# A change to a kernel

A Trainium2 kernel in raw Bass. Each change is traced through the code before it is run; then its result is given, and at the end why.

## The inputs

From the reference program:

~~~python
D_MODEL = 1024
BATCH = 1
SEQ = 256
DEPTH = 2
N_MIXERS = 2
N_ATTN_LAYERS = (DEPTH + 1) // 2
N_HGRN_LAYERS = DEPTH // 2
DILATED_GROUPS = ((128, 1), (512, 4), (2048, 16))
N_GROUPS = len(DILATED_GROUPS)
ATTN_HEADS = 8
ATTN_HEAD_DIM = D_MODEL // ATTN_HEADS
ATTN_WIDTH = ATTN_HEADS * ATTN_HEAD_DIM
NUM_BUCKETS = 32
MAX_DISTANCE = 2048
HGRN_HEADS = 8
HGRN_KDIM = 128
HGRN_VDIM = D_MODEL // HGRN_HEADS
HGRN_FWD = HGRN_HEADS * HGRN_KDIM
HGRN_CHUNK = 64
FFN_HIDDEN = ((8 * D_MODEL // 3 + 255) // 256) * 256
RMS_EPS = 1e-6
kernel_name = "hybrid_dilated_attn_hgrn2_swiglu_adaln"
_drawn_inputs = setup_inputs
def setup_inputs(seed: int = 0) -> dict:
    key = jax.random.key(seed)
    ks = jax.random.split(key, 20)
    f32 = jnp.float32
    def nrm(k, shape, fan_in, mult=1.0):
        return jax.random.normal(k, shape, f32) * (mult * fan_in ** -0.5)
    def gain(k, shape):
        return 1.0 + 0.05 * jax.random.normal(k, shape, f32)
    return {
        "x": jax.random.normal(ks[0], (BATCH, SEQ, D_MODEL), f32),
        "c": jax.random.normal(ks[1], (BATCH, D_MODEL), f32),
        "rel_bias": 0.5 * jax.random.normal(ks[2], (NUM_BUCKETS, N_GROUPS * ATTN_HEADS), f32),
        "ada_w": nrm(ks[3], (DEPTH, D_MODEL, 6 * D_MODEL), D_MODEL, 0.5),
        "ada_b": 0.02 * jax.random.normal(ks[4], (DEPTH, 6 * D_MODEL), f32),
        "norm_mix": gain(ks[5], (DEPTH, D_MODEL)),
        "norm_ffn": gain(ks[6], (DEPTH, D_MODEL)),
        "attn_w_qkv": nrm(ks[7], (N_ATTN_LAYERS, D_MODEL, N_GROUPS * 3 * ATTN_WIDTH), D_MODEL),
        "attn_w_out": nrm(ks[8], (N_ATTN_LAYERS, ATTN_WIDTH, D_MODEL), ATTN_WIDTH),
        "attn_q_gain": gain(ks[9], (N_ATTN_LAYERS, N_GROUPS, ATTN_HEAD_DIM)),
        "attn_k_gain": gain(ks[10], (N_ATTN_LAYERS, N_GROUPS, ATTN_HEAD_DIM)),
        "hgrn_w_in": nrm(ks[11], (N_HGRN_LAYERS, D_MODEL, 2 * HGRN_FWD + 2 * D_MODEL), D_MODEL),
        "hgrn_w_out": nrm(ks[12], (N_HGRN_LAYERS, D_MODEL, D_MODEL), D_MODEL),
        "hgrn_gnorm": gain(ks[13], (N_HGRN_LAYERS, HGRN_VDIM)),
        "hgrn_lower_bounds": jax.random.normal(ks[14], (DEPTH, HGRN_FWD), f32),
        "ffn_w1": nrm(ks[15], (DEPTH, D_MODEL, FFN_HIDDEN), D_MODEL),
        "ffn_w3": nrm(ks[16], (DEPTH, D_MODEL, FFN_HIDDEN), D_MODEL),
        "ffn_w2": nrm(ks[17], (DEPTH, FFN_HIDDEN, D_MODEL), FFN_HIDDEN),
    }
def setup_inputs(seed=0):
    import zlib
    import numpy as np
    out = dict(_drawn_inputs(seed))
    spreads = {}
    factors = {'norm_mix': 4.039,
     'attn_q_gain': 8.0,
     'attn_k_gain': 8.0,
     'hgrn_gnorm': 5.375,
     'hgrn_lower_bounds': 3.429,
     'norm_ffn': 3.932}
    for name, (base, spread) in spreads.items():
        noise = np.random.default_rng([zlib.crc32(name.encode()), seed]).standard_normal(out[name].shape)
        drawn = base * np.exp(spread * noise) if base else spread * noise
        out[name] = __import__('jax').numpy.asarray(drawn.astype(out[name].dtype))
    for name, factor in factors.items():
        out[name] = (out[name] * factor).astype(out[name].dtype)
    return out
~~~

## The kernel

This version passes the check below. Parts that the changes do not touch are left out, as marked.

~~~python
from contextlib import ExitStack
import numpy as np
import concourse.bass as bass
from concourse import mybir
ALU = mybir.AluOpType
ACT = mybir.ActivationFunctionType
AX_X = mybir.AxisListType.X
F32 = mybir.dt.float32
F32R = mybir.dt.float32r
I32 = mybir.dt.int32
P = 128
SEQ = 256
D = 1024
KC = D // P
T = SEQ // P
HEADS = 8
GROUPS = ((128, 1), (512, 4), (2048, 16))
NG = len(GROUPS)
BUCKETS = 32
MAX_DISTANCE = 2048
F = ((8 * D // 3 + 255) // 256) * 256
FC = 256
NF = F // FC
EPS = 1e-6
MASKED = -1e30
UNIT = 2048
RAW = 3
SPL = 3
AHEAD = 2
PAIRS = HEADS // 2
QU = 9
ADA_COLS = D
FIRST = 8
ADA_RING = 2
ADA_BLOCKS = 6 * D // ADA_COLS
ADA_LATE = 2 * KC + PAIRS * QU + 4
LEVELS = 8
PRODUCTS = LEVELS + 2
M_OUT0 = PAIRS * QU
M_FFN0 = M_OUT0 + 4
M_IN = M_FFN0 + 3 * NF
M_OUT1 = M_IN + 16
M_FFN1 = M_OUT1 + 4
UNITS = M_FFN1 + 3 * NF
def distance_table():
    table = np.zeros((NG * BUCKETS + NG, 2 * P + P - 1), np.float32)
    exact = BUCKETS // 2
    for g, (window, dil) in enumerate(GROUPS):
        for i in range(table.shape[1]):
            dist = 2 * P - 1 - i
            if dist < 0 or dist > window or dist % dil:
                table[NG * BUCKETS + g, i] = 1.0
                continue
            large = exact + int(np.log(max(dist, 1) / exact) / np.log(MAX_DISTANCE / exact) * (BUCKETS - exact))
            table[g * BUCKETS + (dist if dist < exact else min(large, BUCKETS - 1)), i] = 1.0
    return table
def mask_rows():
    rows = np.zeros((NG, NG * HEADS), np.float32)
    for g in range(NG):
        rows[g, g * HEADS:(g + 1) * HEADS] = MASKED
    return rows
def pair_masks():
    masks = [np.eye(P, dtype=np.int32)]
    s = np.arange(P)[:, None]
    for level in range(1, LEVELS):
        h = gh(level)
        t = np.arange(P).reshape(-1, 2, h)[:, 1].reshape(1, -1)
        masks.append(((s // (2 * h) == t // (2 * h)) & (s % (2 * h) < h)).astype(np.int32))
    return np.concatenate(masks, axis=1)
def gh(level):
    return 1 << (level - 1)
def hybrid_trunk(nc, a, out):
    TABLE = 2 * P + P - 1
    GH = NG * HEADS
    with ExitStack() as ctx:
        def sb(name, shape, dt=F32):
            return ctx.enter_context(nc.sbuf_tensor(name, shape, dt))
        def sem(name):
            return ctx.enter_context(nc.semaphore(name))
        bank = [ctx.enter_context(nc.psum_tensor(f"bank{i}", [P, 512], F32)) for i in range(8)]
        raw = sb("raw", [P, RAW, UNIT])
        whi = sb("whi", [P, SPL, UNIT], F32R)
        wlo = sb("wlo", [P, SPL, UNIT], F32R)
        ada_w = sb("ada_w", [P, ADA_RING, ADA_COLS])
        acc = sb("acc", [P, 2, ADA_COLS])
        x = sb("x", [P, T, D])
        hT_hi = sb("hT_hi", [P, KC, SEQ], F32R)
        hT_lo = sb("hT_lo", [P, KC, SEQ], F32R)
        oT_hi = sb("oT_hi", [P, KC, SEQ], F32R)
        oT_lo = sb("oT_lo", [P, KC, SEQ], F32R)
        gate = sb("gate", [P, 2, D])
        ident = sb("ident", [P, P])
        ones = sb("ones", [P, P])
        rows = sb("rows", [64, P])
        cols = sb("cols", [P, 64])
        cact = sb("cact", [P, KC])
        mod_a = sb("mod_a", [P, 2, 2, KC])
        mod_b = sb("mod_b", [P, 2, 2, KC])
        lb = sb("lb", [P, 2, KC])
        lbd = sb("lbd", [P, KC])
        small = sb("small", [P, 64])
        eps = sb("eps", [P, 1])
        late_gate = sb("late_gate", [P, D])
        arena = sb("arena", [P, 14336])
        def part(at, shape):
            v = arena[:, at:at + int(np.prod(shape))]
            if len(shape) > 1:
                names = "abcd"[:len(shape)]
                v = v.rearrange(f"p ({' '.join(names)}) -> p {' '.join(names)}",
                                **{k: n for k, n in zip(names, shape)})
            return v
# ... lines 112 to 135 left out
        Am = part(12288, [3, 512])
        sq = sb("sq", [P, T, 512])
        masks = sb("masks", [P, (LEVELS + 1) * P // 2], I32)
        def hidT(v, n):
            return v[:, 2 * (n % 2):2 * (n % 2) + 2, :]
        scratch = nc.dram_tensor("bias_rows", (GH, TABLE), F32, kind="Internal").ap()
        raw_in = [sem(f"raw_in{i}") for i in range(RAW)]
        ada_in = [sem(f"ada_in{i}") for i in range(ADA_RING)]
        first_in = [sem(f"first_in{i}") for i in range(FIRST)]
        bias_in = [sem(f"bias_in{i}") for i in range(2)]
        names = """x_in rows_in masks_in rel_in tab_out out_done
            rounded split pe_unit
            pool_setup
            cols_t cols_s cact_s lbd_s lb_s
# ... lines 150 to 156 left out
            r_nat r_tr r_tev r_fg r_k r_ln r_G r_D r_E r_q r_mm r_A r_zero r_X r_o r_oev r_osq r_ored r_oln r_orstd
            r_on r_otr r_ohi r_olo""".split()
        s = {n: sem(n) for n in names}
        block = ctx.enter_context(nc.Block())
        def cols_of(w, c0, n, k0, nk):
            return w.rearrange("(k p) n -> p k n", p=P)[:, k0:k0 + nk, c0:c0 + n]
        def pieces(m):
            if m < M_OUT0:
                pr, j = divmod(m, QU)
                w = a["attn_w_qkv"][0]
                col = lambda g, which: (3 * g + which) * D + pr * 256
                if j == 8:
                    return [(cols_of(w, col(2, 2), 256, 0, 8), 8, 0, 256)]
                k0 = 4 * (j % 2)
                left, right = ((j // 2, 0), (j // 2, 1)) if j < 6 else ((0, 2), (1, 2))
                return [(cols_of(w, col(*left), 256, k0, 4), 4, 0, 256), (cols_of(w, col(*right), 256, k0, 4), 4, 256, 256)]
            if M_IN <= m < M_OUT1:
                c, j = divmod(m - M_IN, 2)
                first = [1024, 0, 2048, 1536, 512, 2560, 3072, 3584][c]
                return [(cols_of(a["hgrn_w_in"][0], first, 512, 4 * j, 4), 4, 0, 512)]
            for base, w in ((M_OUT0, a["attn_w_out"][0]), (M_OUT1, a["hgrn_w_out"][0])):
                if base <= m < base + 4:
                    return [(cols_of(w, 0, 1024, 2 * (m - base), 2), 2, 0, 1024)]
            layer, r = (0, m - M_FFN0) if m < M_IN else (1, m - M_FFN1)
            kind, j = ffn_step(r)
            if kind == 2:
                return [(cols_of(a["ffn_w2"][layer], 0, 1024, 2 * j, 2), 2, 0, 1024)]
            return [(cols_of(a["ffn_w1"][layer], j * FC, FC, 4 * kind, 4), 4, 0, FC),
                    (cols_of(a["ffn_w3"][layer], j * FC, FC, 4 * kind, 4), 4, FC, FC)]
        def ffn_step(r):
            if r < 2:
                return r, 0
            if r == 3 * NF - 1:
                return 2, NF - 1
            j, k = divmod(r + 1, 3)
            return (k, j) if k < 2 else (2, j - 1)
        def hidden_after(r):
            kind, j = ffn_step(r)
            return 0 if r == 2 else j + 1 if kind == 2 and j < NF - 1 else None
        need, came = [], [0] * RAW
        for m in range(UNITS):
            came[m % RAW] += 16 * len(pieces(m))
            need.append(came[m % RAW])
        def load_bias(sp, h):
            if h >= 2:
                sp.wait_ge(s["att_nm"], 2 * (h - 1))
            skewed = bass.AP(scratch.tensor, h * TABLE, [[1, P], [HEADS * TABLE, NG], [1, SEQ]])
            sp.dma_start(bias[:, h % 2], skewed).then_inc(bias_in[h % 2], 16)
        @block.sync
        def _(sp):
            sp.dma_start(x[:], a["x"][0].rearrange("(t p) d -> p t d", p=P)).then_inc(s["x_in"], 16)
            for n, (name, r0, nr) in enumerate(ROWS):
                src = a[name].rearrange(ROW_AP[name], d=P)
                sp.dma_start(rows[r0:r0 + nr, :], src).then_inc(s["rows_in"], 16)
            for g in range(NG):
                sp.wait_ge(s["pool_setup"], 4)
                sp.dma_start(rel3[g * BUCKETS:(g + 1) * BUCKETS, g * HEADS:(g + 1) * HEADS],
                             a["rel_bias"][:, g * HEADS:(g + 1) * HEADS]).then_inc(s["rel_in"], 16)
            sp.dma_start(rel3[NG * BUCKETS:, :], a["mask_rows"]).then_inc(s["rel_in"], 16)
            sp.dma_start(tabw, a["distance_table"]).then_inc(s["rel_in"], 16)
            for m in range(UNITS):
                if m == 0:
                    sp.wait_ge(s["ada_used"], KC)
                if m >= RAW:
                    sp.wait_ge(s["split"], m - RAW + 1)
                for src, nk, c0, n in pieces(m):
                    slot = raw[:, m % RAW, :].rearrange("p (k n) -> p k n", k=nk)
                    sp.dma_start(slot[:, :, c0:c0 + n], src).then_inc(raw_in[m % RAW], 16)
                if m == 2:
                    sp.dma_start(masks[:], a["pair_masks"]).then_inc(s["masks_in"], 16)
                    sp.wait_ge(s["tab_cp"], 1)
                    sp.dma_start(scratch, tabT).then_inc(s["tab_out"], 16)
                    sp.wait_ge(s["tab_out"], 16)
                    load_bias(sp, 0)
                    load_bias(sp, 1)
                for h in range(2, HEADS):
                    if m == QU * (h // 2 + 1) + 4 * (h % 2):
                        load_bias(sp, h)
            for t in range(T):
                sp.wait_ge(s["res"], 4 * 3 + 2 * (t + 1))
                sp.dma_start(out[0, t * P:(t + 1) * P, :], x[:, t]).then_inc(s["out_done"], 16)
            sp.wait_ge(s["out_done"], 16 * T)
        @block.gpsimd
        def _(pool):
            pool.memset(ident[:], 0.0).then_inc(s["pool_setup"], 1)
            pool.memset(ones[:], 1.0).then_inc(s["pool_setup"], 1)
            pool.memset(eps[:], EPS).then_inc(s["pool_setup"], 1)
            pool.memset(rel3, 0.0).then_inc(s["pool_setup"], 1)
            pool.wait_ge(s["pool_setup"], 1)
            pool.affine_select(out=ident[:], in_=ident[:], compare_op=ALU.not_equal, fill=1.0, base=0,
                               pattern=[[-1, P]], channel_multiplier=1).then_inc(s["pool_setup"], 1)
            for n in range(2 * ADA_BLOCKS * KC):
                layer, b, k = n // (ADA_BLOCKS * KC), n // KC % ADA_BLOCKS, n % KC
                if k == 0:
                    blk = ADA_BLOCKS * layer + b
                    if blk >= 2:
                        pool.wait_ge(s["ada_red"], tasks_until(blk - 2))
                        pool.memset(acc[:, blk % 2], 0.0).then_inc(s["ada_zero"], 1)
                    pool.wait_ge(s["ada_zero"], max(1, blk))
                    pool.dma_start(acc[0:1, blk % 2, :], a["ada_b"][layer:layer + 1, b * ADA_COLS:(b + 1) * ADA_COLS]
                                   ).then_inc(s[f"adab_in{blk % 2}"], 16)
                if n < 2 * KC:
                    if n >= FIRST:
                        pool.wait_ge(s["ada_used"], n - FIRST + 1)
                    pool.dma_start(first_w[n % FIRST], a["ada_w"][layer, k * P:(k + 1) * P, b * ADA_COLS:(b + 1) * ADA_COLS]
                                   ).then_inc(first_in[n % FIRST], 16)
                    continue
                if n >= 2 * KC + ADA_RING:
                    pool.wait_ge(s["ada_used"], n - ADA_RING + 1)
                pool.dma_start(ada_w[:, n % ADA_RING], a["ada_w"][layer, k * P:(k + 1) * P, b * ADA_COLS:(b + 1) * ADA_COLS]
                               ).then_inc(ada_in[n % ADA_RING], 16)
            def rec_diff(half, level):
                E, G = rE[:, level % 2], rG[half]
                pool.wait_ge(s["r_G"], half + 1)
                if LEVELS * half + level > 2:
                    pool.wait_ge(s["r_q"], LEVELS * half + level - 2)
                if level < LEVELS:
                    h = gh(level)
                    v = lambda y: y.rearrange("p (b two h) -> p b two h", two=2, h=h)
                    mid = v(G)[:, :, 0, h - 1:h].to_broadcast([P, 1024 // (2 * h), h])
                    pool.tensor_tensor(v(E)[:, :, 0, :], mid, v(G)[:, :, 0, :], ALU.subtract)
                    i = pool.tensor_tensor(v(E)[:, :, 1, :], v(G)[:, :, 1, :], mid, ALU.subtract)
                else:
                    v = lambda y: y.rearrange("p (h t n) -> p h t n", t=2, n=P)
                    end = v(G)[:, :, 0, P - 1:P].to_broadcast([P, 4, P])
                    pool.tensor_tensor(v(E)[:, :, 0, :], end, v(G)[:, :, 0, :], ALU.subtract)
                    i = pool.tensor_copy(v(E)[:, :, 1, :], v(G)[:, :, 1, :])
                i.then_inc(s["r_D"], 1)
            for half in range(2):
                for level in range(1, LEVELS + 1):
                    rec_diff(half, level)
        PURE = PAIRS * QU
        def chunk_end(n):
            pr, c = divmod(n, 5)
            return pr * QU + (2 * c + 2 if c < 4 else 9)
        def blocks_of(qt):
            return [(g, kt) for g in range(NG) for kt in range(qt + 1)]
        LATE = 4 * (PAIRS - 1)
        def second(J):
            return J > LATE and J % 2 == 1
        def before(J):
            return J - 1 if J > LATE else J
        def probs(J):
            return (part(9216, [384]), part(9600, [384])) if second(J) else (prob, probT)
        def stat(J, i):
            c = (48 if second(J) else 24) + i
            return small[:, c:c + 1]
        def score_bank(J):
            return bank[6] if second(J) else bank[4]
        def out_bank(J):
            return bank[6][:, 384:512] if second(J) else bank[7][:, 0:P]
        @block.tensor
        def _(pe):
            def unit(m, lhs_hi, lhs_lo, nk, k0, n, dst, first, last, tiles=range(T), tile_done=None):
                sl = m % SPL
                w = [v[:, sl, :].rearrange("p (k n) -> p k n", k=nk) for v in (whi, wlo)]
                pe.wait_ge(s["split"], m + 1)
                for t in tiles:
                    for k in range(nk):
                        hi = lhs_hi[:, k0 + k, t * P:(t + 1) * P]
                        lo = lhs_lo[:, k0 + k, t * P:(t + 1) * P]
                        for c, d in enumerate(dst[t]):
                            cut = slice(c * 512, c * 512 + n)
                            for q, (l, r) in enumerate(((hi, w[0]), (hi, w[1]), (lo, w[0]))):
                                mm = nc.tensor.matmul(d[:, 0:n], l, r[:, k, cut],
                                                      start=first and k == 0 and q == 0,
                                                      stop=last and k == nk - 1 and q == 2)
                    if t == 0 and tile_done is not None:
                        mm.then_inc(s[tile_done], 1)
                if t == T - 1:
                    mm.then_inc(s["pe_unit"], 1)
            def norm_t(q, t):
                pe.wait_ge(s["xn_s"], 2 * q + t + 1)
                if q and t:
                    pe.wait_ge(s["ada_ev"], pv[1])
                for g in range(2):
                    for k in range(4):
                        c = (4 * g + k) * P
                        mm = nc.tensor.transpose(bank[4 + 2 * t + g][:, k * P:(k + 1) * P], xn[:, t, c:c + P], ident[:])
                    mm.then_inc(s["xn_tr"], 1)
            def first_units(q, m, dst):
                for t in range(T):
                    for j in range(2):
                        if q and (t, j) == (0, 1):
                            norm_t(q, 1)
                        pe.wait_ge(s["xn_lo"], 4 * q + 2 * t + j + 1)
                        unit(m + j, hT_hi, hT_lo, 4, 4 * j, 512, dst, j == 0, j == 1, tiles=(t,))
# ... lines 344 to 370 left out
            def qkv_unit(m):
# ... lines 372 to 379 left out
                b = 2 * (n % 2)
                nk, w = (8, 256) if j == 8 else (4, 512)
                unit(m, hT_hi, hT_lo, nk, 0 if j == 8 else 4 * (j % 2), w, [[bank[b]], [bank[b + 1]]],
                     j % 2 == 0, j % 2 == 1 or j == 8)
            def qk_transposes(n, which):
                pe.wait_ge(s["qk_norm"], n + 1)
                pe.wait_ge(s["qk_tev"], 2 * n + which)
                for h in range(2):
                    for t in range(T):
                        c = t * 512 + (2 * which + h) * P
                        mm = nc.tensor.transpose(bank[6][:, h * SEQ + t * P:h * SEQ + (t + 1) * P],
                                                 qkn[:, n % 2, c:c + P], ident[:])
                mm.then_inc(s["qk_tr"], 1)
# ... lines 393 to 406 left out
            def att_transposes(J):
                qt = 1 - J % 2
                pe.wait_ge(s["att_pn"], J + 1)
                for i in range(len(blocks_of(qt))):
                    dst = score_bank(J) if i < 4 else bank[5]
                    mm = nc.tensor.transpose(dst[:, i % 4 * P:(i % 4 + 1) * P], probs(J)[0][:, i * P:(i + 1) * P],
                                             ident[:])
                mm.then_inc(s["att_tr"], 1)
# ... lines 415 to 428 left out
            def qkv_extra(m):
                pr, j = divmod(m, QU)
                if pr >= 1:
                    J = 4 * (pr - 1) + j // 2
                    if j % 2 == 0 and j < 8:
                        att_scores(J)
                    if j % 2 == 0 and j > 0:
                        att_values(J - 1)
                    if j % 2 == 1:
                        att_transposes(J)
                if pr < PAIRS and 3 <= j <= 8:
                    qk_transposes(3 * pr + (j - 3) // 2, (j - 3) % 2)
# ... lines 441 to 447 left out
            Y = [[bank[0], bank[1]], [bank[2], bank[3]]]
            def out_tile(v, t):
                unit(M_OUT0 + v, oT_hi, oT_lo, 2, 2 * v, 512, Y, v == 0, False, tiles=(t,))
# ... lines 451 to 504 left out
            def hidden_transposes(f, jt):
                if jt is None:
                    return
                n = NF * f + jt
                pe.wait_ge(s["f_hid"], n + 1)
                if n:
                    pe.wait_ge(s["f_lo"], n)
                for k in range(2):
                    for t in range(T):
                        mm = nc.tensor.transpose(bank[6][:, k * SEQ + t * P:k * SEQ + (t + 1) * P],
                                                 hid[:, t, k * P:(k + 1) * P], ident[:])
                mm.then_inc(s["f_tr"], 1)
# ... lines 517 to 520 left out
            def rec_transposes(n):
                pe.wait_ge(s["r_nat"], (1, 2, 4, 5)[n])
                if n:
                    pe.wait_ge(s["r_tev"], n)
                else:
                    pe.wait_ge(s["ada_ev"], pv[1])
                for h in range(4):
                    for t in range(T):
                        mm = nc.tensor.transpose(bank[6 + h // 2][:, h % 2 * SEQ + t * P:h % 2 * SEQ + (t + 1) * P],
                                                 nat[:, t, h * P:(h + 1) * P], ident[:])
                mm.then_inc(s["r_tr"], 1)
# ... lines 532 to 577 left out
            def rec_out_transposes(half, t):
                pe.wait_ge(s["r_on"], 2 * half + t + 1)
                for h in range(4):
                    mm = nc.tensor.transpose(bank[6 + t][:, h * P:(h + 1) * P],
                                             rV[:, t, (4 * half + h) * P:(4 * half + h + 1) * P], ident[:])
                mm.then_inc(s["r_otr"], 1)
# ... lines 584 to 616 left out
        def _(act):
            count = {}
            def copy(dst, src):
                return nc.scalar.activation(dst, src, ACT.Copy)
            def round_unit(m):
                if m >= UNITS:
                    return
                act.wait_ge(raw_in[m % RAW], need[m])
                if m >= SPL:
                    act.wait_ge(s["pe_unit"], m - SPL + 1)
                copy(whi[:, m % SPL, :], raw[:, m % RAW, :]).then_inc(s["rounded"], 1)
            def ada_row(r):
                blk, _, half = TASKS[r]
                layer, what = divmod(blk, ADA_BLOCKS)
                act.wait_ge(s["ada_red"], r + 1)
                dst = late_gate if (layer, what) == (1, 5) else gate[:, what // 5, :]
                copy(dst[:, half:half + 512], bank[7][:]).then_inc(s["ada_ev"], 1)
            def rsqrt(dst, src, ln_sem, out_sem, n, scale):
                nc.scalar.activation(dst, src, ACT.Ln, bias=eps[:, 0:1], scale=scale).then_inc(s[ln_sem], 1)
                act.wait_ge(s[ln_sem], n + 1)
                nc.scalar.activation(dst, dst, ACT.Exp, scale=-0.5).then_inc(s[out_sem], 1)
# ... lines 638 to 650 left out
            def norm_round(q, t):
                layer, sub = q // 2, q % 2
                cut = slice(t * P, (t + 1) * P)
                act.wait_ge(s["xn_tr"], 4 * q + 2 * t + 2)
                if q == 0:
                    act.wait_ge(s["xn_aff"], t + 1)
                    copy(hT_hi[:, 0:4, cut], hT[:, 0:4, cut]).then_inc(s["xn_hi"], 1)
                    act.wait_ge(s["ada_ev"], 3)
                for kc in range(4, KC):
                    i = nc.scalar.activation(hT[:, kc, cut], bank[5 + 2 * t][:, (kc - 4) * P:(kc - 3) * P],
                                             ACT.Identity, bias=mod_b[:, layer, sub, kc:kc + 1],
                                             scale=mod_a[:, layer, sub, kc:kc + 1])
                i.then_inc(s["xn_aff_s"], 1)
                if q:
                    act.wait_ge(s["xn_aff"], 2 * q + t + 1)
                    copy(hT_hi[:, 0:4, cut], hT[:, 0:4, cut]).then_inc(s["xn_hi"], 1)
                act.wait_ge(s["xn_aff_s"], 2 * q + t + 1)
                copy(hT_hi[:, 4:8, cut], hT[:, 4:8, cut]).then_inc(s["xn_hi"], 1)
            act.wait_ge(s["cols_s"], 1)
            nc.scalar.activation(cact[:], cols[:, 0:KC], ACT.Silu).then_inc(s["cact_s"], 1)
            act.wait_ge(s["lbd_s"], 1)
            nc.scalar.activation(lb[:, 0, :], lbd[:], ACT.Sigmoid).then_inc(s["lb_s"], 1)
            nc.scalar.preload_act_table_set("natural_log_exp_and_others")
            for t in range(T):
                norm_stats(0, t)
            round_unit(0)
            norm_round(0, 0)
            round_unit(1)
            norm_round(0, 1)
            def qk_square(n):
                act.wait_ge(s["pe_unit"], chunk_end(5 * (n // 3) + n % 3))
                if n:
                    act.wait_ge(s["qk_red"], n)
                b = 2 * ((5 * (n // 3) + n % 3) % 2)
                for t in range(T):
                    i = nc.scalar.activation(sq[:, t], bank[b + t][:], ACT.Square)
                i.then_inc(s["qk_sq"], 1)
            def qk_rsqrt(n):
                act.wait_ge(s["qk_red"], n + 1)
                if n:
                    act.wait_ge(s["qk_norm"], n)
                rsqrt(small[:, 16:24], small[:, 8:16], "qk_ln", "qk_rstd", n, 1.0 / P)
            def qk_evac(n, which):
                pr, g = divmod(n, 3)
                act.wait_ge(s["qk_tr"], 2 * n + which + 1)
                if pr >= 2:
                    act.wait_ge(s["att_s"], 4 * (pr - 1))
                view = lambda y: y.rearrange("p (b t) -> p b t", t=P)
                dst, src = view((qT, kT)[which][:, pr % 2, g, :]), view(bank[6][:])
                if which == 0:
                    src = src[:, :, ::-1]
                nc.scalar.activation(dst, src, ACT.Copy, scale=gains[:, which * NG + g:which * NG + g + 1]
                                     ).then_inc(s["qk_tev"], 1)
            def v_evac(pr, c):
                n = 5 * pr + 3 + c
                act.wait_ge(s["pe_unit"], chunk_end(n))
                if pr >= 2:
                    act.wait_ge(s["att_pv"], 4 * (pr - 1))
                b = 2 * (n % 2)
                for t in range(T):
                    i = copy(vN[:, pr % 2, t, 512:768], bank[b + t][:, 0:256]) if c else \
                        copy(vN[:, pr % 2, t, 0:512], bank[b + t][:])
                i.then_inc(s["v_ev"], 1)
            def att_exp(J):
                w = 768 if J % 2 == 0 else 384
                act.wait_ge(s["att_nm"], J + 1)
                pr_ = probs(J)[0][:, 0:w]
                nc.scalar.activation(pr_, pr_, ACT.Exp, bias=stat(J, 2), accum_out=stat(J, 3)).then_inc(s["att_p"], 1)
            def att_evac(J):
                act.wait_ge(s["att_tr"], J + 1)
                if J:
                    act.wait_ge(s["att_pv"], before(J))
                if J % 2 == 0:
                    copy(probT[:, 0:512], bank[4][:])
                    i = copy(probT[:, 512:768], bank[5][:, 0:256])
                else:
                    i = copy(probs(J)[1][:, 0:384], score_bank(J)[:, 0:384])
                i.then_inc(s["pt_ev"], 1)
            def att_out(J):
                h, qt = J // 2, 1 - J % 2
                act.wait_ge(s["att_pv"], J + 1)
                copy(oT_hi[:, h, qt * P:(qt + 1) * P], out_bank(J)[:, ::-1]).then_inc(s["ot_hi"], 1)
            def qkv_extra(m):
# ... lines 734 to 738 left out
                if pr >= 1:
                    J = 4 * (pr - 1) + j // 2
# ... lines 741 to 753 left out
            for m in range(PURE):
                round_unit(m + AHEAD)
                qkv_extra(m)
            round_unit(M_OUT0 + AHEAD)
            att_exp(LATE)
            att_exp(LATE + 1)
            round_unit(M_OUT0 + 1 + AHEAD)
            att_evac(LATE)
            att_evac(LATE + 1)
            att_out(LATE)
            att_out(LATE + 1)
            round_unit(M_OUT0 + 2 + AHEAD)
            att_exp(LATE + 2)
            att_exp(LATE + 3)
# ... lines 768 to 770 left out
            att_out(LATE + 3)
            round_unit(M_OUT0 + 3 + AHEAD)
            def ffn(f, base):
                norm_stats(2 * f + 1, 0)
# ... lines 775 to 782 left out
                for r in range(3 * NF):
                    kind, j = ffn_step(r)
                    round_unit(base + r + AHEAD)
                    if kind == 1:
                        n = NF * f + j
                        act.wait_ge(s["pe_unit"], base + r + 1)
                        if n:
                            act.wait_ge(s["f_hid"], n)
# ... lines 791 to 794 left out
                    if jt is not None:
                        n = NF * f + jt
                        act.wait_ge(s["f_tr"], n + 1)
                        if n >= 2:
                            act.wait_ge(s["pe_unit"], base_of(n - 2) + 1)
                        copy(hidT(oT_hi, n), bank[6][:].rearrange("p (k t) -> p k t", k=2)).then_inc(s["f_hi"], 1)
            ffn(0, M_FFN0)
# ... lines 802 to 807 left out
            def rec_exp(half, level):
                n = LEVELS * half + level - 1
                act.wait_ge(s["r_D"], n + 1)
                nc.scalar.activation(rE[:, level % 2], rE[:, level % 2], ACT.Exp).then_inc(s["r_E"], 1)
            def rec_cross(half):
                act.wait_ge(s["r_mm"], PRODUCTS * (half + 1))
                if half:
                    act.wait_ge(s["r_o"], 2)
                copy(Am[:, 2], bank[5][:]).then_inc(s["r_X"], 1)
            def rec_out(half):
                for t in range(T):
                    act.wait_ge(s["r_o"], 2 * half + t + 1)
                    if half:
                        act.wait_ge(s["r_ored"], 2)
                    nc.scalar.activation(sq[:, t], bank[6 + t][:], ACT.Square).then_inc(s["r_osq"], 1)
                for t in range(T):
                    copy(rV[:, t, half * 512:(half + 1) * 512], bank[6 + t][:]).then_inc(s["r_oev"], 1)
            def rec_rsqrt(half):
                act.wait_ge(s["r_ored"], 2 * half + 2)
                c = 8 * half
                rsqrt(small[:, 48 + c:56 + c], small[:, 32 + c:40 + c], "r_oln", "r_orstd", half, 1.0 / P)
            def rec_out_round(half, t):
                act.wait_ge(s["r_otr"], 2 * half + t + 1)
                nc.scalar.activation(oT_hi[:, 4 * half:4 * half + 4, t * P:(t + 1) * P],
                                     bank[6 + t][:].rearrange("p (h t) -> p h t", t=P), ACT.Copy,
                                     scale=cols[:, GNORM0:GNORM0 + 1]).then_inc(s["r_ohi"], 1)
            def rec_transposed(n):
                half = n // 2
                act.wait_ge(s["r_tr"], n + 1)
                dst = rq[half] if n % 2 else rk[half]
                for g in range(2):
                    i = nc.scalar.activation(dst[:, g * 512:(g + 1) * 512], bank[6 + g][:],
                                             ACT.Silu if n % 2 else ACT.Sigmoid)
                i.then_inc(s["r_tev"], 1)
                nc.scalar.preload_act_table_set("natural_log_exp_and_others")
            def rec_log(half):
                act.wait_ge(s["r_fg"], half + 1)
                if half:
                    act.wait_ge(s["r_G"], half)
                nc.scalar.activation(logf, forget, ACT.Ln).then_inc(s["r_ln"], 1)
            def rec_chunk(c):
                act.wait_ge(s["pe_unit"], M_IN + 2 * c + 2)
                b = 2 * (c % 2)
                if c in (1, 3, 4):
# ... lines 852 to 866 left out
            for step in range(16):
# ... lines 868 to 871 left out
                for half, o in products_at(step):
                    if o >= 2:
                        rec_exp(half, o - 1)
                round_unit(M_IN + step + AHEAD)
                if step == 9:
                    rec_transposed(2)
# ... lines 878 to 880 left out
                    rec_out(0)
                if step == 13:
                    rec_rsqrt(0)
                if step == 15:
                    for t in range(T):
                        rec_out_round(0, t)
                if step % 2:
                    rec_chunk(step // 2)
            rec_cross(1)
            round_unit(M_OUT1 + AHEAD)
            round_unit(M_OUT1 + 1 + AHEAD)
            rec_out(1)
            rec_rsqrt(1)
            for t in range(T):
                rec_out_round(1, t)
            round_unit(M_OUT1 + 2 + AHEAD)
            round_unit(M_OUT1 + 3 + AHEAD)
            ffn(1, M_FFN1)
        @block.vector
        def _(dve):
            def fp(v):
                return v.bitcast(F32)
            def split_unit(m):
                if m >= UNITS:
                    return
                dve.wait_ge(s["rounded"], m + 1)
                nc.vector.tensor_tensor(wlo[:, m % SPL, :], raw[:, m % RAW, :], fp(whi[:, m % SPL, :]), ALU.subtract
                                        ).then_inc(s["split"], 1)
            def ada_op(n):
                blk, k = divmod(n, KC)
                if n < 2 * KC:
                    w = first_w[n % FIRST]
                    dve.wait_ge(first_in[n % FIRST], 16 * (n // FIRST + 1))
                else:
                    w = ada_w[:, n % ADA_RING]
                    dve.wait_ge(ada_in[n % ADA_RING], 16 * ((n - 2 * KC) // ADA_RING + 1))
                if k == 0:
                    dve.wait_ge(s[f"adab_in{blk % 2}"], 16 * (blk // 2 + 1))
                if n < 2 * KC:
                    for half, signal in enumerate(("ada_half", "ada_used")):
                        if n:
                            dve.wait_ge(s[signal], n)
                        cut = slice(half * 512, (half + 1) * 512)
                        nc.vector.scalar_tensor_tensor(out=acc[:, blk % 2, cut], in0=w[:, cut],
                                                       scalar=cact[:, k:k + 1], in1=acc[:, blk % 2, cut],
                                                       op0=ALU.mult, op1=ALU.add).then_inc(s[signal], 1)
                    return
                dve.wait_ge(s["ada_used"], n)
                nc.vector.scalar_tensor_tensor(out=acc[:, blk % 2], in0=w, scalar=cact[:, k:k + 1],
                                               in1=acc[:, blk % 2], op0=ALU.mult, op1=ALU.add
                                               ).then_inc(s["ada_used"], 1)
            def ada_evac(r, b=7):
                blk, kind, half = TASKS[r]
# ... lines 934 to 950 left out
            def scale_gain(layer, sub, src, c=0, n=KC):
                first = NORM0 + (2 * sub + layer) * KC + c
                g = cols[:, first:first + n]
                return nc.vector.scalar_tensor_tensor(out=mod_a[:, layer, sub, c:c + n], in0=src, scalar=1.0, in1=g,
                                                      op0=ALU.add, op1=ALU.mult)
            done = [0]
            def refine(y, ss, n, c, inv):
                v, w = small[:, c:c + n], small[:, c + n:c + 2 * n]
                nc.vector.tensor_scalar(v, ss, -0.5 * inv, -0.5 * EPS, ALU.mult, ALU.add)
                nc.vector.tensor_tensor(w, y, y, ALU.mult).then_inc(s["newton"], 1)
                dve.wait_ge(s["newton"], done[0] + 1)
                nc.vector.tensor_tensor(w, w, v, ALU.mult).then_inc(s["newton"], 1)
                dve.wait_ge(s["newton"], done[0] + 2)
                nc.vector.scalar_tensor_tensor(out=y, in0=w, scalar=1.5, in1=y, op0=ALU.add, op1=ALU.mult
                                               ).then_inc(s["newton"], 1)
                dve.wait_ge(s["newton"], done[0] + 3)
                done[0] += 3
            def norm_scale(q, t):
                dve.wait_ge(s["xn_rstd"], 2 * q + t + 1)
                refine(small[:, 2 + t:3 + t], small[:, t:t + 1], 1, 4 + 2 * t, 1.0 / D)
                nc.vector.tensor_scalar(xn[:, t], x[:, t], small[:, 2 + t:3 + t], None, ALU.mult
                                        ).then_inc(s["xn_s"], 1)
            def norm_affine(q, t):
                layer, sub = q // 2, q % 2
                dve.wait_ge(s["xn_tr"], 4 * q + 2 * t + 1)
                for kc in range(4):
                    i = nc.vector.tensor_scalar(hT[:, kc, t * P:(t + 1) * P], bank[4 + 2 * t][:, kc * P:(kc + 1) * P],
                                                mod_a[:, layer, sub, kc:kc + 1], mod_b[:, layer, sub, kc:kc + 1],
                                                ALU.mult, ALU.add)
                i.then_inc(s["xn_aff"], 1)
            def norm_rest(q, t):
                for g in range(2):
                    dve.wait_ge(s["xn_hi"], 4 * q + 2 * t + g + 1)
                    v = lambda y: y[:, 4 * g:4 * g + 4, t * P:(t + 1) * P]
                    nc.vector.tensor_tensor(v(hT_lo), v(hT), fp(v(hT_hi)), ALU.subtract).then_inc(s["xn_lo"], 1)
            def boundary(q, last_unit):
                residual(q - 1, last_unit, range(3))
                if q == 2:
                    ada_evac(AT_NORM[2][0])
                norm_scale(q, 0)
                residual(q - 1, last_unit, range(3, 4))
                norm_affine(q, 0)
                norm_rest(q, 0)
                split_unit(last_unit + AHEAD)
                norm_scale(q, 1)
                norm_affine(q, 1)
                norm_rest(q, 1)
            def residual(q, last_unit, blocks):
                g = gate[:, 0, :] if q % 2 == 0 else (gate[:, 1, :] if q == 1 else late_gate)
                for b in blocks:
# ... lines 1001 to 1003 left out
                    if b == 2:
                        dve.wait_ge(s["pe_unit"], last_unit + 1)
                    cut = slice(c * 512, (c + 1) * 512)
                    n = 4 * q + b
# ... lines 1008 to 1016 left out
            nc.vector.tensor_scalar(cols[:, GAIN0:GAIN0 + NG], cols[:, GAIN0:GAIN0 + NG], float(P) ** -0.5, None,
                                    ALU.mult).then_inc(s["cols_s"], 1)
            nc.vector.tensor_tensor(lbd[:], cols[:, LB0 + KC:LB0 + 2 * KC], cols[:, LB0:LB0 + KC], ALU.subtract
                                    ).then_inc(s["lbd_s"], 1)
            dve.wait_ge(s["lb_s"], 1)
            nc.vector.tensor_scalar(lb[:, 1, :], lb[:, 0, :], -1.0, 1.0, ALU.mult, ALU.add).then_inc(s["lbd_s"], 1)
            dve.wait_ge(s["cact_s"], 1)
            dve.wait_ge(s["ada_zero"], 1)
            for n in range(2 * KC):
                ada_op(n)
                if n == 1:
                    dve.wait_ge(s["tab_mm"], 1)
                    nc.vector.tensor_copy(tabT, bank[1][0:GH, 0:TABLE]).then_inc(s["tab_cp"], 1)
                if n in (4, 5):
                    norm_scale(0, n - 4)
                if n == 12:
                    ada_evac(0, 3)
            split_unit(0)
            ada_evac(1, 3)
            dve.wait_ge(s["ada_ev"], 2)
            norm_affine(0, 0)
            ada_evac(2, 2)
            norm_rest(0, 0)
            norm_affine(0, 1)
            split_unit(1)
            norm_rest(0, 1)
            def qk_reduce(n):
                dve.wait_ge(s["qk_sq"], n + 1)
                if n:
                    dve.wait_ge(s["qk_rstd"], n)
                nc.vector.tensor_reduce(small[:, 8:16], sq[:, :, :].rearrange("p t (h d) -> p (t h) d", d=P), AX_X,
                                        ALU.add).then_inc(s["qk_red"], 1)
            def qk_normalise(n):
                dve.wait_ge(s["qk_rstd"], n + 1)
                if n >= 2:
                    dve.wait_ge(s["qk_tr"], 2 * (n - 1))
                if n == 0:
                    dve.wait_ge(s["tab_out"], 16)
                refine(small[:, 16:24], small[:, 8:16], 8, 32, 1.0 / P)
                b = 2 * ((5 * (n // 3) + n % 3) % 2)
                for t in range(T):
                    r = small[:, 16 + 4 * t:20 + 4 * t].rearrange("p (h o) -> p h o", o=1).to_broadcast([P, 4, P])
                    i = nc.vector.tensor_tensor(qkn[:, n % 2, t * 512:(t + 1) * 512].rearrange("p (h d) -> p h d", d=P),
                                                bank[b + t][:].rearrange("p (h d) -> p h d", d=P), r, ALU.mult)
                i.then_inc(s["qk_norm"], 1)
            def att_max(J):
                h, qt = J // 2, 1 - J % 2
                dve.wait_ge(s["att_s"], J + 1)
                if J:
                    dve.wait_ge(s["att_tr"], before(J))
                dve.wait_ge(bias_in[h % 2], 16 * (h // 2 + 1))
                if qt:
                    nc.vector.tensor_tensor_reduce(prob[:, 0:512].rearrange("p (g k) -> p g k", g=2),
# ... lines 1070 to 1085 left out
            def att_normalise(J):
                w = 768 if J % 2 == 0 else 384
                dve.wait_ge(s["att_p"], J + 1)
                nc.vector.reciprocal(stat(J, 4), stat(J, 3)).then_inc(s["att_rs"], 1)
                dve.wait_ge(s["att_rs"], J + 1)
                pr_ = probs(J)[0][:, 0:w]
                nc.vector.tensor_scalar(pr_, pr_, stat(J, 4), None, ALU.mult
                                        ).then_inc(s["att_pn"], 1)
            def att_out(J):
                h, qt = J // 2, 1 - J % 2
                dve.wait_ge(s["ot_hi"], J + 1)
                cut = slice(qt * P, (qt + 1) * P)
                nc.vector.tensor_tensor(oT_lo[:, h, cut], out_bank(J)[:, ::-1], fp(oT_hi[:, h, cut]), ALU.subtract
                                        ).then_inc(s["ot_ev"], 1)
            def qkv_extra(m):
                pr, j = divmod(m, QU)
                J = 4 * (pr - 1) + j // 2
# ... lines 1103 to 1114 left out
            for m in range(PURE):
                split_unit(m + AHEAD)
                qkv_extra(m)
                for r in tasks_at(m):
                    ada_evac(r)
            split_unit(M_OUT0 + AHEAD)
            for J in (LATE, LATE + 1):
                att_max(J)
            for J in (LATE, LATE + 1):
                att_normalise(J)
            split_unit(M_OUT0 + 1 + AHEAD)
            for n in range(2):
                ada_op(ADA_LATE - 4 + n)
# ... lines 1128 to 1131 left out
            for J in (LATE + 2, LATE + 3):
                att_normalise(J)
            split_unit(M_OUT0 + 2 + AHEAD)
            for n in range(2, 4):
                ada_op(ADA_LATE - 4 + n)
            for J in (LATE + 2, LATE + 3):
                att_out(J)
            def ffn(f, base):
                q = 2 * f + 1
                boundary(q, base - 1)
                for r in range(3 * NF):
                    kind, j = ffn_step(r)
                    if r < 3 * NF - 1:
                        split_unit(base + r + AHEAD)
                    if kind == 1:
                        n = NF * f + j
# ... lines 1148 to 1155 left out
                    if jt is not None:
                        n = NF * f + jt
                        dve.wait_ge(s["f_hi"], n + 1)
                        nc.vector.tensor_tensor(hidT(oT_lo, n), bank[6][:].rearrange("p (k t) -> p k t", k=2),
                                                fp(hidT(oT_hi, n)), ALU.subtract).then_inc(s["f_lo"], 1)
                    if f == 0:
                        rest = 2 * ADA_BLOCKS * KC - ADA_LATE
# ... lines 1163 to 1189 left out
            def rec_scale(half, level):
# ... lines 1191 to 1199 left out
                E = v(rE[:, level % 2])
                Z = v(rZ[:, level % 2])
# ... lines 1202 to 1221 left out
            def rec_squares(half, t):
                n = 2 * half + t
                dve.wait_ge(s["r_osq"], n + 1)
                c = 32 + 8 * half + 4 * t
                nc.vector.tensor_reduce(small[:, c:c + 4], sq[:, t].rearrange("p (h d) -> p h d", d=P), AX_X, ALU.add
                                        ).then_inc(s["r_ored"], 1)
# ... lines 1228 to 1240 left out
            def rec_out_rest(half, t):
                dve.wait_ge(s["r_ohi"], 2 * half + t + 1)
                cut = slice(t * P, (t + 1) * P)
                nc.vector.scalar_tensor_tensor(out=oT_lo[:, 4 * half:4 * half + 4, cut],
                                               in0=bank[6 + t][:].rearrange("p (h t) -> p h t", t=P),
                                               scalar=cols[:, GNORM0:GNORM0 + 1],
                                               in1=fp(oT_hi[:, 4 * half:4 * half + 4, cut]),
                                               op0=ALU.mult, op1=ALU.subtract).then_inc(s["r_olo"], 1)
            dve.wait_ge(s["masks_in"], 16)
            for step in range(16):
                scales = [(half, o - 1) for half, o in products_at(step) if o >= 2]
                takes = [(half, o) for half, o in products_at(step - 1) if o < PRODUCTS - 1]
                for n in range(2):
                    if n < len(takes):
                        rec_take(*takes[n])
                    if n < len(scales):
                        rec_scale(*scales[n])
                split_unit(M_IN + step + AHEAD)
                if step == 1:
                    ada_evac(len(TASKS) - 1)
# ... lines 1261 to 1269 left out
            for half, o in products_at(15):
                if o < PRODUCTS - 1:
                    rec_take(half, o)
            split_unit(M_OUT1 + AHEAD)
            split_unit(M_OUT1 + 1 + AHEAD)
            for t in range(T):
                rec_squares(1, t)
            for t in range(T):
                rec_gate(1, t)
            for t in range(T):
                rec_out_rest(1, t)
            split_unit(M_OUT1 + 2 + AHEAD)
            ffn(1, M_FFN1)
            residual(3, UNITS - 1, range(4))
ROWS = [("c", 0, 8), ("norm_mix", 8, 16), ("norm_ffn", 24, 16), ("attn_q_gain", 40, 3), ("attn_k_gain", 43, 3),
        ("hgrn_lower_bounds", 46, 16), ("hgrn_gnorm", 62, 1)]
ROW_AP = {"c": "a (k d) -> (a k) d", "norm_mix": "a (k d) -> (a k) d", "norm_ffn": "a (k d) -> (a k) d",
          "attn_q_gain": "a g d -> (a g) d", "attn_k_gain": "a g d -> (a g) d",
          "hgrn_lower_bounds": "a (k d) -> (a k) d", "hgrn_gnorm": "a d -> a d"}
NROWS = 63
NORM0, GAIN0, LB0, GNORM0 = 8, 40, 46, 62
TASKS = [(blk, kind, c0) for blk in range(2 * ADA_BLOCKS)
         for kind, c0 in ([("row", 0), ("row", 512)] if blk % ADA_BLOCKS in (2, 5) else
                          [(KC // 2, 0), (KC // 2, 512)] if blk == 1 else [(KC, 0)])]
def tasks_until(block):
    return sum(1 for t in TASKS if t[0] <= block)
def tasks_at(m):
    late = {3: [9], 8: [10], 14: [11], 15: [12], 20: [13]}
    return {9: [3], 10: [4], 18: [5], 26: [6]}.get(m, []) + late.get(m - M_FFN0, [])
AT_NORM = {1: (7, 8), 2: (14, 15)}
TRANSPOSED = (2, 4, 8, 10)
def products_at(step):
    half, first = (0, 5) if step < 11 else (1, 11)
    return [(half, 2 * (step - first) + i) for i in range(2)] if first <= step < first + 5 else []
def base_of(n):
    f, j = divmod(n, NF)
    return (M_FFN0, M_FFN1)[f] + (3 * (j + 1) + 1 if j < NF - 1 else 3 * NF - 1)
_INS = ["x", "c", "rel_bias", "ada_w", "ada_b", "norm_mix", "norm_ffn", "attn_w_qkv", "attn_w_out", "attn_q_gain",
        "attn_k_gain", "hgrn_w_in", "hgrn_w_out", "hgrn_gnorm", "hgrn_lower_bounds", "ffn_w1", "ffn_w3", "ffn_w2"]
def kernel(**inputs):
# ... lines 1310 to 1314 left out
    data = {name: _np.ascontiguousarray(inputs[name]) for name in _INS}
    data |= {"distance_table": distance_table(), "mask_rows": mask_rows(), "pair_masks": pair_masks()}
    arrays, args = {}, {}
    for name, v in data.items():
        arrays[f"in_{name}_dram"] = v
        args[name] = nc.dram_tensor(f"in_{name}_dram", v.shape, _mybir.dt.from_np(v.dtype), kind="ExternalInput").ap()
    out = nc.dram_tensor("out_0_dram", (1, SEQ, D), F32, kind="ExternalOutput").ap()
# ... lines 1322 to 1325 left out
~~~

## The check

Each version is built for the chip and then run in the instruction-level simulator with its race detector on. The run must end, and the outputs must be finite and agree with the reference within bounds. A version can fail by a data race, a semaphore race, a deadlock, NaN or inf, wrong values, a read of memory that it has not written, or a refusal by the build. The simulator fills memory that was never written with NaN and refuses most reads of bytes that still belong to an earlier tile. The race detector takes semaphore waits and drains, with what follows from them, as order. Queue order serves between TensorE's matmuls and transposes, except in the row-tile case below; on another engine it does not order a compute instruction's write after an earlier compute instruction's read, whatever the distance. It also counts as data races, when nothing orders them, two engines on one PSUM bank and 32-partition quadrant, reads included; two matmuls from different row tiles of one tiling mode into one bank and quadrant; and two Pool instructions in which different Q7 cores both read or both write the same 16 partitions, the cores being counted from each operand's start partition. A wait on an engine's compute instruction covers its earlier compute instructions. Most reads of SBUF or PSUM bytes last written under another tensor's name are refused, padding included.

## Change 1, to the kernel above

~~~diff
--- before.py
+++ after.py
@@ -24,9 +24,9 @@
 EPS = 1e-6
 MASKED = -1e30
 UNIT = 2048
-RAW = 3
-SPL = 3
-AHEAD = 2
+RAW = 5
+SPL = 4
+AHEAD = 3
 PAIRS = HEADS // 2
 QU = 9
 ADA_COLS = D
@@ -78,9 +78,11 @@
         def sem(name):
             return ctx.enter_context(nc.semaphore(name))
         bank = [ctx.enter_context(nc.psum_tensor(f"bank{i}", [P, 512], F32)) for i in range(8)]
-        raw = sb("raw", [P, RAW, UNIT])
+        ring_at = -(-nc.sbuf_base // 64) * 64
+        ring = sb("ring", [P, RAW * UNIT + 16])
+        raw = nc.alloc_sbuf_tensor_at("raw", [P, RAW, UNIT], F32, offset=ring_at)
+        wlo = nc.alloc_sbuf_tensor_at("wlo", [P, RAW, UNIT], F32R, offset=ring_at)
         whi = sb("whi", [P, SPL, UNIT], F32R)
-        wlo = sb("wlo", [P, SPL, UNIT], F32R)
         ada_w = sb("ada_w", [P, ADA_RING, ADA_COLS])
         acc = sb("acc", [P, 2, ADA_COLS])
         x = sb("x", [P, T, D])
@@ -218,7 +220,7 @@
                 if m == 0:
                     sp.wait_ge(s["ada_used"], KC)
                 if m >= RAW:
-                    sp.wait_ge(s["split"], m - RAW + 1)
+                    sp.wait_ge(s["pe_unit"], m - RAW + 1)
                 for src, nk, c0, n in pieces(m):
                     slot = raw[:, m % RAW, :].rearrange("p (k n) -> p k n", k=nk)
                     sp.dma_start(slot[:, :, c0:c0 + n], src).then_inc(raw_in[m % RAW], 16)
@@ -308,8 +310,7 @@
         @block.tensor
         def _(pe):
             def unit(m, lhs_hi, lhs_lo, nk, k0, n, dst, first, last, tiles=range(T), tile_done=None):
-                sl = m % SPL
-                w = [v[:, sl, :].rearrange("p (k n) -> p k n", k=nk) for v in (whi, wlo)]
+                w = [v.rearrange("p (k n) -> p k n", k=nk) for v in (whi[:, m % SPL, :], wlo[:, m % RAW, :])]
                 pe.wait_ge(s["split"], m + 1)
                 for t in tiles:
                     for k in range(nk):
@@ -904,7 +905,7 @@
                 if m >= UNITS:
                     return
                 dve.wait_ge(s["rounded"], m + 1)
-                nc.vector.tensor_tensor(wlo[:, m % SPL, :], raw[:, m % RAW, :], fp(whi[:, m % SPL, :]), ALU.subtract
+                nc.vector.tensor_tensor(wlo[:, m % RAW, :], raw[:, m % RAW, :], fp(whi[:, m % SPL, :]), ALU.subtract
                                         ).then_inc(s["split"], 1)
             def ada_op(n):
                 blk, k = divmod(n, KC)
~~~

### Trace

1. The hunks, in the diff's order.
   - Constants: `RAW` 3→5, `SPL` 3→4, `AHEAD` 2→3. They set the ring slots, the `raw_in` semaphores, `need`, and every `round_unit(... + AHEAD)` and `split_unit(... + AHEAD)`.
   - Allocation: a `ring` of 5·2048+16 floats, with `raw` (F32) and `wlo` (F32R) both placed at `ring_at`. `whi` has four slots.
   - Sync queue: a reload of slot m%5 waits on `pe_unit` instead of `split`.
   - `unit`: `whi` is indexed by m%SPL and `wlo` by m%RAW.
   - `split_unit`: it writes `wlo[:, m % RAW, :]`, the bytes it reads as `raw`.

2. Space. Before, three tensors of 3·8192 B took 73728 B per partition. Now 40960+64+32768 = 73792 B are taken. Growth is 64 B plus alignment. Adding the other printed `sb` tensors (`arena` 57344, the four hT/oT tensors 32768, `x`, `acc`, `ada_w` and `gate` 8192 each, `late_gate` and `sq` 4096 each, `masks` 2304, and small ones) gives about 209632 B. The Trainium skill's SBUF page leaves about 208 KiB usable. This fits as far as printed lines go. Lines 112 to 135 are left out, so the exact total cannot be formed.

3. Does the alias stay inside `ring`? `ring_at` is at most 63 B above the base read before `ring` is allocated, and `ring` has 64 B of slack beyond 40960. The last slot therefore ends inside it. Nothing printed accesses `ring` itself.

4. Is the in-place subtraction legal? Input `raw[:, m%5]` and output `wlo[:, m%5]` are the same addresses in the same element order. `tensor_tensor` on fp32 runs in the 1× mode, with no split of the pattern in halves, so each element is read before its own place is written. This closes.

5. Is reuse of a slot ordered? For m=5, slot 0, the sync queue waits `pe_unit` ≥ 1, which is unit 0's last matmul. That matmul followed `split` ≥ 1, which followed `rounded` ≥ 1, so the ScalarE read, VectorE read and write, and TensorE read precede the reload. For m = UNITS-1 the same formula waits for unit UNITS-6. For `whi`, `round_unit(4)` waits `pe_unit` ≥ 1, again unit 0. Every unit fills 2048 columns (4·512, 8·256 or 2·1024), so no part of a slot stays under the old name once its split has run. The ring is sound, provided that every unit is split.

6. Is every unit rounded and split? Before the main loop, ScalarE runs:
   - `round_unit(0)`, `norm_round(0, 0)`, `round_unit(1)`, `norm_round(0, 1)`.

   The loop is then `for m in range(PURE): round_unit(m + AHEAD)`. With `AHEAD` = 2 its first trip handled unit 2. With `AHEAD` = 3 its first trip handles unit 3. The VectorE prologue has `split_unit(0)` and `split_unit(1)`, and its loop starts at `split_unit(m + AHEAD)` = 3. The diff leaves both prologues alone. The printed lines between prologue and loop are function definitions on both engines. Unit 2 is therefore neither rounded nor split.

7. Do the semaphores stop TensorE before unit 2, making this a hang?
   - ScalarE: units 0 and 1 give `rounded` = 2. Trip m=0 calls `round_unit(3)`: `raw_in[3]` is full, 3 < SPL so there is no `pe_unit` wait, and `rounded` becomes 3. Trip m=1 calls `round_unit(4)`: it waits `raw_in[4]` and `pe_unit` ≥ 1, and `rounded` becomes 4.
   - VectorE: trip m=0 calls `split_unit(3)`, which waits `rounded` ≥ 4. The increment for unit 4 satisfies it. `split` becomes 3.
   - TensorE: `unit(2)` waits `split` ≥ 3. The split of unit 3 satisfies it.

   The printed head of TensorE's `qkv_extra` does nothing for pr=0 and j<3. Parts of `qkv_unit` and of ScalarE's and VectorE's `qkv_extra` bodies are left out. In the ScalarE helpers, `qk_square(0)` needs `pe_unit` ≥ 2, which units 0 and 1 supply with `split` at 2. A hang before unit 2 would need ScalarE's hidden `qkv_extra(0)` to wait on VectorE's own `qkv_extra(0)`; no printed line shows that.

8. What does `unit(2)` read? Its operands are `whi[:, 2 % 4, :]` and `wlo[:, 2 % 5, :]`.
   - `whi` slot 2 is written only by units 2, 6, 10 and so on. Unit 2 is skipped, and `round_unit(6)` waits `pe_unit` ≥ 3, which is after TensorE has finished unit 2. The slot has no printed writer before the read. The first matmul, k=0 and q=0, takes `w[0]`, which is this slot.
   - `wlo` slot 2 was filled only by the DMA of unit 2, under the name `raw`. The second matmul, q=1, reads it as `wlo`, which was not written under that name.

   So the first matmul meets memory that was never written.

9. Is there also a race there? The DMA of unit 2 signals `raw_in[2]`. Only `round_unit(2)` would have waited for that first count, so no printed wait on `raw_in[2]` orders this DMA before TensorE's q=1 read of the same bytes. The DMA page of the Trainium skill says completion is not FIFO per issuing engine. The read of `wlo` across names is a second fault, on the instruction after the first.

10. What lies further on? VectorE trip m=1 calls `split_unit(4)`, which waits `rounded` ≥ 5, supplied by `round_unit(5)` in ScalarE's trip m=2. If ScalarE's hidden `qkv_extra(1)` waits for a VectorE reduction issued after `split_unit(4)`, the engines hold each other. At the tail, `rounded` can reach only UNITS-1, while `split_unit(UNITS-1)` asks for UNITS, so a run that got that far would hang. Both lie after `unit(2)` has been released in step 7.

11. Weighing. The aliased ring is correctly ordered by `pe_unit`, and space should suffice. The fault is the prologue depth: two units are primed where `AHEAD` = 3 needs three. The counting waits let TensorE into unit 2, and its first matmul reads the unwritten `whi` slot 2. Ranked by order met: the unwritten read (also a read across names in `wlo`), then a hang. If the read were let through, NaN would follow. The forecast is a refused read of memory never written.

Verdict before the run: it reads memory that it has not written, or goes out of bounds (chance of passing: 2 in 100).

### Result

The version read memory that it had not written, or went out of bounds.

~~~text
RuntimeError: Attempt to read data for sbuf tensor whi (id: 9) accessed memory that's uninitialized
~~~

## Trying a fix

Steps 6 to 8 hold: the message's `whi` read of uninitialized memory is `unit(2)` reading slot 2 % 4, unfilled since `AHEAD` became 3. The repair must prime unit 2 once on ScalarE and once on VectorE, which also supplies step 9's missing `raw_in[2]` wait.

~~~diff
--- before.py
+++ after.py
@@ -679,4 +679,5 @@
             round_unit(1)
             norm_round(0, 1)
+            round_unit(2)
             def qk_square(n):
                 act.wait_ge(s["pe_unit"], chunk_end(5 * (n // 3) + n % 3))
@@ -1042,4 +1043,5 @@
             split_unit(1)
             norm_rest(0, 1)
+            split_unit(2)
             def qk_reduce(n):
                 dve.wait_ge(s["qk_sq"], n + 1)
~~~

Units 0, 1 and 2 are now primed, the loops continue at 3, and the later calls cover each unit once, so `rounded` and `split` reach `UNITS`. Trip m still waits for `pe_unit` ≥ m, as before the change. Both new calls follow the first normalisation, so neither blocks it. No space is added. What remains is a left-out wait or an alias that relied on the old depth or on the sync queue's `split` wait; a pass is likely. Chance of passing: 88 in 100.

The patched version passed the check.

The run confirms that the two added calls suffice for the check (the patched version was not run on a chip). They cure the fault and keep the whole change: the aliased ring, the `pe_unit` reload wait and the deeper prefetch. They add no order beyond what unit 2 needs, and the printed code shows no other place to mend. Neither hunk was tested alone. The left-out waits and aliases that the forecast feared did no harm here.

## Why change 1 failed

The deciding rule is that a semaphore carries a count and no unit number, so a wait for a count accepts a later unit's increment in place of a skipped one. That comes from the code; the refusal of an unwritten read comes from the check. Before the change, two primed units and a first trip of `0 + AHEAD` = 2 left no gap.

A chip would be harmed (not run): stale SBUF would be multiplied as weights, and in a run that got that far `rounded` would end one short of what `split_unit(UNITS - 1)` asks.

The trace in hindsight. The forecast was right, and by the real cause. Steps 6 to 8 decided it and hold, step 7's counts showing why TensorE was let through instead of stopped.

The result settles step 7's doubt about a hang before `unit(2)`, and step 2's doubt about space, which rested on left-out lines: the version was built and ran. Step 10's middle-trip hang in the failing version rested on hidden `qkv_extra` lines and stays open (not run).

The second fault of step 9, the read of `wlo` across names, is absent from the patched version: `round_unit(2)` waits on `raw_in[2]` and `split_unit(2)` follows it. The aliased ring of steps 3 to 5 passed in the simulator there.

To carry over. When a change raises a prefetch distance such as `AHEAD`, list the first index of the loop on each engine that runs ahead by that distance, and check that every unit below it is handled before the loop: a counting semaphore can accept a later unit's increment in place of the skipped one.
